# A change to a kernel

A Trainium2 kernel in raw Bass. Each change is traced through the code before it is run; then its result is given, and at the end why.

## The inputs

From the reference program:

~~~python
D_MODEL = 1024
BATCH = 1
SEQ = 2048
DEPTH = 1
CHUNK = 64
Q_BLOCK = 128
MLA_HEADS = 8
QK_NOPE_DIM = 64
QK_ROPE_DIM = 32
V_HEAD_DIM = 64
Q_LORA_RANK = 256
KV_LORA_RANK = 128
ROPE_THETA = 10000.0
ATTN_WIDTH = MLA_HEADS * V_HEAD_DIM
CONV_GROUPS = 8
CONV_DIM = D_MODEL // 2
CONV_WIDTH = 3
MIX_WIDTH = ATTN_WIDTH + CONV_DIM
IN_SIZES = (Q_LORA_RANK, KV_LORA_RANK, QK_ROPE_DIM, CONV_DIM, CONV_DIM, CONV_DIM)
IN_COLS = sum(IN_SIZES)
IN_OFFSETS = tuple(int(v) for v in np.cumsum(IN_SIZES)[:-1])
N_GROUPS = 4
EXPERTS_PER_GROUP = 8
N_EXPERTS = N_GROUPS * EXPERTS_PER_GROUP
TOP_K = 2
D_EXPERT = 256
DISPATCH_BLOCK = 128
N_MOD = 6
RMS_EPS = 1e-6
NEG_INF = -1e30
kernel_name = 'hymba_mla_shortconv_hmoe_adaln_block'
~~~

The reference program's inputs, by name, type and shape:

~~~text
x: float32 [1, 2048, 1024]
c: float32 [1, 1024]
positions: int32 [1, 2048]
w_ada: float32 [1, 1024, 6144]
b_ada: float32 [1, 6144]
norm1_g: float32 [1, 1024]
w_in: float32 [1, 1024, 1952]
q_norm_g: float32 [1, 256]
kv_norm_g: float32 [1, 128]
w_uq: float32 [1, 256, 768]
w_uk: float32 [1, 128, 512]
w_uv: float32 [1, 128, 512]
conv_w: float32 [1, 3, 512]
conv_b: float32 [1, 512]
attn_out_g: float32 [1, 512]
conv_out_g: float32 [1, 512]
w_out: float32 [1, 1024, 1024]
norm2_g: float32 [1, 1024]
w_router_group: float32 [1, 1024, 4]
b_router_group: float32 [1, 4]
w_router_expert: float32 [1, 1024, 32]
b_router_expert: float32 [1, 32]
w_exp_gate: float32 [1, 32, 1024, 256]
w_exp_up: float32 [1, 32, 1024, 256]
w_exp_down: float32 [1, 32, 256, 1024]
final_g: float32 [1024]
~~~

## The kernel

This version passes the check below. Parts that the changes do not touch are left out, as marked.

~~~python
import math
from contextlib import ExitStack
import numpy as np
import concourse.bass as bass
from concourse import mybir
P = 128
F32 = mybir.dt.float32
F32R = mybir.dt.float32r
BF16 = mybir.dt.bfloat16
I32 = mybir.dt.int32
ALU = mybir.AluOpType
ACT = mybir.ActivationFunctionType
# ... lines 13 to 15 left out
S = 2048
NT = S // P
# ... lines 18 to 20 left out
HEADS = 8
NOPE = 64
ROPE = 32
QKD = NOPE + ROPE
VD = 64
# ... lines 26 to 28 left out
ATTN = HEADS * VD
# ... lines 30 to 38 left out
CAPB = CAP - P
# ... lines 40 to 43 left out
SM = 1.0 / math.sqrt(QKD)
# ... lines 45 to 83 left out
class Steps:
# ... lines 85 to 87 left out
    def __call__(self, ins, sem=None):
# ... lines 89 to 92 left out
    def wait(self):
        if self.last is not None:
            n = self.count[self.last.name]
            self.eng.wait_ge(self.last, n if self.it is None else self.it * self.per[self.last.name] + n)
    def enter(self, it, per):
        self.it, self.per, self.base, self.last = it, {s.name: n for s, n in per.items()}, dict(self.count), None
    def leave(self, trips):
        self.wait()
        for k, n in self.count.items():
            made = n - self.base.get(k, 0)
            assert made == self.per.get(k, 0), (k, made)
            self.count[k] = n + made * (trips - 1)
# ... lines 105 to 131 left out
def project(nc, T, st):
    with ExitStack() as ctx:
        sb = lambda name, shape, dt=F32: ctx.enter_context(nc.sbuf_tensor(name, shape, dt))
        sem = lambda name: st["done_sems"].append(ctx.enter_context(nc.semaphore(name))) or st["done_sems"][-1]
        cst, cols, modc, csil, g1row, g2row, fgrow, cs, qn, kvn, KR, mix_dram, mod_dram = (st[k] for k in (
            "cst", "cols", "modc", "csil", "g1row", "g2row", "fgrow", "cs", "qn", "kvn", "KR", "mix_dram", "mod_dram"))
# ... lines 138 to 156 left out
        bank = ctx.enter_context(nc.psum_tensor("pbank", [P, 8, 512], F32))
# ... lines 158 to 171 left out
        dve_step = sem("dve_step0")
# ... lines 173 to 176 left out
        def at(n):
            return slice(n * 512, (n + 1) * 512)
        def made(n, user):
            return n * NU + USERS.index(user) + 1
        def slice_made(S):
            return made(S // SLICES, SLICE_USER[S % SLICES])
        def half_of(n, user):
            return bank[:, 4 + (made(n, user) - 1) % 4]
# ... lines 185 to 193 left out
        def _(sp):
# ... lines 195 to 201 left out
            def load_slice(S):
# ... lines 203 to 207 left out
                else:
                    h = ROPE // 2
                    sp.dma_start(wraw[:, j, :, 0:NOPE + ROPE], w_in[:, :, KR_COL - NOPE:KR_COL + ROPE]).then_inc(ld_w[j], 16)
                    sp.dma_start(wraw[:, j, :, QKD:QKD + h], w_in[:, :, KR_COL + h:KR_COL + ROPE]).then_inc(ld_w[j], 16)
                    sp.dma_start(wraw[:, j, :, QKD + h:P], w_in[:, :, KR_COL:KR_COL + h]).then_inc(ld_w[j], 16)
# ... lines 213 to 232 left out
            sp.dma_start(wuq[:, :, 0:HEADS * QKD], q).then_inc(ld_up, 16)
            sp.dma_start(wuq[:, :, HEADS * QKD:], q[:, :, 0:QKD]).then_inc(ld_up, 16)
            for w, name, more in ((wuk, "w_uk", 1), (wuv, "w_uv", 2)):
                src = T[name].rearrange("l p n -> p (l n)")
                sp.dma_start(w[:, 0:HEADS * NOPE], src).then_inc(ld_up, 16)
                sp.dma_start(w[:, HEADS * NOPE:], src[:, 0:more * NOPE]).then_inc(ld_up, 16)
# ... lines 239 to 257 left out
        def _(po):
            def load_half(h, j):
                first, ks = 2 * D + h * LATE_W, slice(j * KD // 2, (j + 1) * KD // 2)
# ... lines 261 to 286 left out
        def _(pe):
            ones = cst[:, C_ONE:C_ONE + P]
            def turn(n, k):
                if n * KD + k >= 4:
                    pe.wait_ge(hf_done, n * KD + k - 3)
                for q in range(GT):
                    ins = pe.transpose(bank[:, k % 4, q * P:(q + 1) * P], xt[:, q, k * P:(k + 1) * P],
                                       cst[:, C_ID:C_ID + P])
                ins.then_inc(turned, 1)
            def free_half(n, user):
                U = made(n, user) - 1
# ... lines 298 to 323 left out
            pe.transpose(bank[:, 7, 0:R_ALL], prow[0:R_ALL, :], cst[0:R_ALL, C_ID:C_ID + R_ALL]
                         ).then_inc(cols_turned, 1)
            for j in range(2):
                pe.wait_ge(acc_ready, j + 1)
                for k in range(KD):
                    ins = pe.matmul(bank[:, 6, j * KD + k:j * KD + k + 1], acc[:, j, k * P:(k + 1) * P],
# ... lines 330 to 348 left out
        def _(ve):
            V = Steps(ve, dve_step)
# ... lines 351 to 354 left out
            def angles(n):
                posf, turn = cs[:, at(n)], turns[:]
                if n == 0:
                    ve.wait_ge(ld_pos, 16)
                V.wait()
                V(ve.tensor_copy(posf, posi[:, at(n)]))
                V.wait()
                V(ve.tensor_scalar(posf, posf, cst[:, C_FREQ:C_FREQ + 1], None, ALU.mult))
                V.wait()
                V(ve.tensor_scalar(turn, posf, 1 / TWO_PI, cst[:, C_TURN:C_TURN + 1], ALU.mult, ALU.add))
                V.wait()
                V(ve.tensor_scalar(turn, turn, ROUND, ROUND, ALU.add, ALU.subtract))
                for part in (PI_1, PI_2, PI_3, PI_4):
                    V.wait()
                    V(ve.scalar_tensor_tensor(posf, turn, -part, posf, ALU.mult, ALU.add))
                V.wait()
                V(ve.tensor_scalar(posf, posf, cst[:, C_PHASE:C_PHASE + 1], PI_IN, ALU.add, ALU.min))
                V.wait()
                V(ve.tensor_scalar(posf, posf, -PI_IN, None, ALU.max), angle_ready)
            def signs(n):
                ve.wait_ge(sines_done, n + 1)
                V(ve.tensor_scalar(cs[:, at(n)], cs[:, at(n)], cst[:, C_SIGN:C_SIGN + 1], None, ALU.mult))
                V.wait()
                V(ve.memset(cs[0:64, at(n)], 1.0))
            def x_means(n):
                if n < NG:
                    ve.wait_ge(x_squared, GT * (n + 1))
                    V.wait()
                    V(ve.tensor_scalar(sr[:], ss[:], 1 / D, EPS, ALU.mult, ALU.add))
                    V.wait()
# ... lines 385 to 392 left out
            def inverse(n, user, j, width):
                ve.wait_ge(product_done, made(n, user))
                V.wait()
                V(ve.tensor_scalar(rq[:, j], half_of(n, user), 1 / width, EPS, ALU.mult, ALU.add), dve_read)
                V.wait()
                V(ve.reciprocal(rq[:, j], rq[:, j]), inverse_ready)
            def gate_in(n, g):
                ve.wait_ge(product_done, made(n, f"c{g}"))
                ve.wait_ge(*read_by(n, f"u{g}"))
                V.wait()
                V(ve.tensor_copy(z[:, 0:TAPS - 1], halo[:, g]))
                V(ve.tensor_tensor(z[:, TAPS - 1:], half_of(n, f"c{g}"), uc[:], ALU.mult), dve_read)
                V.wait()
# ... lines 406 to 408 left out
                for i in (1, 0):
                    V.wait()
                    V(ve.scalar_tensor_tensor(t3[:], z[:, i:i + 512], tap(i), t3[:], ALU.mult, ALU.add))
            def gate_out(n, g):
                ve.wait_ge(product_done, made(n, f"b{g}"))
                if n * NCH + g >= 2:
                    ve.wait_ge(conv_stored[g % 2], 16 * ((n * NCH + g) // 2))
                V.wait()
                V(ve.tensor_tensor(conv[:, g % 2], half_of(n, f"b{g}"), t3[:], ALU.mult), conv_done)
            def late_half(h, j):
# ... lines 419 to 422 left out
                for k in range(j * KD // 2, (j + 1) * KD // 2):
                    V.wait()
# ... lines 425 to 430 left out
            V(ve.tensor_copy(cols[:, 0:R_ALL], bank[:, 7, 0:R_ALL]))
            V(ve.memset(halo[:], 0.0))
            ve.wait_ge(silu_done, 1)
            for j in range(2):
                a, w = acc[:, j, 0:D], wada[j]
                ve.wait_ge(ld_wada[j], 16)
                V.wait()
                V(ve.tensor_scalar(a, w[:, 0:D], csil[:, 0:1], None, ALU.mult))
                for k in range(1, KD):
                    V.wait()
# ... lines 441 to 445 left out
            V.wait()
            V(ve.tensor_tensor(modc[:, 0:16], bank[:, 6, 0:16], cols[:, 0:16], ALU.add))
            V.wait()
# ... lines 449 to 455 left out
            for n in range(NG):
                for s in range(SLICES):
# ... lines 458 to 468 left out
                    if s == 3:
                        x_means(n + 1)
                        ve.wait_ge(product_done, made(n, "kr"))
                        if n:
                            ve.wait_ge(conv_stored[1], 16 * n * NCH // 2)
                        V.wait()
                        V(ve.tensor_tensor(t4[64:128], half_of(n, "kr")[64:128], cs[64:128, at(n)], ALU.mult), dve_read)
# ... lines 476 to 484 left out
                    if s == 6:
                        ve.wait_ge(product_done, made(n, "fold"))
# ... lines 487 to 494 left out
        def _(act):
            A = Steps(act, silu_done)
            def split_slice(S):
                if S < NG * SLICES:
# ... lines 499 to 501 left out
                    A(act.activation(whi[:, S % 3], wraw[:, S % 2], ACT.Copy), whi_done)
            def squares(n, tiles):
                if n < NG:
# ... lines 505 to 507 left out
                    for q in tiles:
                        A.wait()
                        A(act.activation(xsq, xt[:, q], ACT.Square, accum_out=ss[:, q:q + 1]), x_squared)
            def root_x(n):
                if n < NG:
                    act.wait_ge(x_mean, n + 1)
                    A(act.activation(rx[:], sr[:], ACT.Sqrt), x_root)
                    if n:
                        A.wait()
                        for q in range(GT):
                            A(act.activation(xt[:, q], xt[:, q], ACT.Identity, scale=rx[:, q:q + 1]), x_scaled)
            def copy_in(n, k):
                if n < NG:
# ... lines 521 to 523 left out
                    A(act.activation(hf[:, k % 2], bank[:, k % 4], ACT.Identity, scale=modc[:, 8 + k:9 + k],
                                     bias=modc[:, k:k + 1]), hf_done)
                    if n >= 2 and k == 0:
                        act.wait_ge(product_done, made(n - 2, USERS[-1]))
                    A.wait()
                    A(act.activation(hhi[:, n % 2, k], hf[:, k % 2], ACT.Copy), hi_done)
            def evacuate(n, user, to, j):
                act.wait_ge(product_done, made(n, user))
                A(act.activation(to, half_of(n, user), ACT.Copy))
                if n and j == 0:
                    act.wait_ge(product_done, made(n - 1, "sumkv"))
                    act.wait_ge(*read_by(n - 1, f"c{NCH - 1}"))
                A(act.activation(sq[:, j], half_of(n, user), ACT.Square), act_read)
            def root(n, j):
                act.wait_ge(inverse_ready, 2 * n + j + 1)
                A(act.activation(rq[:, j], rq[:, j], ACT.Sqrt), scale_ready)
            def copy_u(n, g):
                act.wait_ge(product_done, made(n, f"u{g}"))
                act.wait_ge(product_done, made(n, "sumq"))
                if n or g:
                    act.wait_ge(*read_by(n if g else n - 1, f"c{g - 1 if g else NCH - 1}"))
                A(act.activation(uc[:], half_of(n, f"u{g}"), ACT.Copy), act_read)
            act.wait_ge(ld_small, 16 * 11)
            A(act.activation(csil[:], ccol, ACT.Silu), silu_done)
# ... lines 548 to 555 left out
            for n in range(NG):
                for s in range(SLICES):
# ... lines 558 to 563 left out
                    if s == 2:
                        act.wait_ge(angle_ready, n + 1)
                        A(act.activation(cs[:, at(n)], cs[:, at(n)], ACT.Sin), sines_done)
                        evacuate(n, "kv", kvn[:, at(n)], 2)
                        squares(n + 1, (2, 3))
                    if s == 3:
                        root_x(n + 1)
                    if s in (4, 7, 10, 13):
                        copy_u(n, (s - 4) // 3)
                    if s == 5:
                        root(n, 0)
                    if s == 6:
                        root(n, 1)
                    if 0 <= s - TURN_AFTER - 1 < KD:
                        copy_in(n + 1, s - TURN_AFTER - 1)
GQ = 4
GROUPS = NT // GQ
STEP_OF = [(g, kt) for g in range(GROUPS) for kt in range(GQ * (g + 1))]
STEPS_HEAD = len(STEP_OF)
CHUNK_OF = [(i, n) for i in range(NT) for n in range(i // GQ + 1)]
assert len(CHUNK_OF) == STEPS_HEAD
AHEAD = 20
LEAD = 1
TILE_END = [CHUNK_OF.index((i, i // GQ)) for i in range(NT)]
SPREAD = [TILE_END[GQ * (g + 1) - 1] + 2 - AHEAD for g in range(GROUPS)]
SPREAD_AT = {m % STEPS_HEAD: (g, m < 0) for g, m in enumerate(SPREAD)}
MAXIMA_AHEAD = sum(c < AHEAD for c in TILE_END)
GROUPS_AHEAD = sum(m < 0 for m in SPREAD)
PART_AT = {2 + 3 * c: c for c in range(8)}
KEYS_AFTER, QUERIES_SPLIT_AFTER, QUERIES_REST_AFTER = 1, 2, 3
V_PARTS = NT // 4
LAG = 2
# ... lines 596 to 602 stand in the diff
    with ExitStack() as ctx:
        sb = lambda name, shape, dt=F32: ctx.enter_context(nc.sbuf_tensor(name, shape, dt))
        sem = lambda name: ctx.enter_context(nc.semaphore(name))
        cst, cols, cs, qn, kvn, KR, mix_dram = (st[k] for k in (
            "cst", "cols", "cs", "qn", "kvn", "KR", "mix_dram"))
        Qhi, Qlo = sb("Qhi", [P, 2, S], F32R), sb("Qlo", [P, 2, S], F32R)
        Khi, Klo = sb("Khi", [P, 2, S], F32R), sb("Klo", [P, 2, S], F32R)
# ... lines 610 to 616 stand in the diff
        wuq, wuk, wuv = (st[k] for k in ("wuq", "wuk", "wuv"))
        wq, wk = sb("wq", [P, 2, KQ, P]), sb("wk", [P, 2, NOPE])
        cmax, nmax = sb("cmax", [P, 2, 4]), sb("nmax", [P, NT])
        bank = ctx.enter_context(nc.psum_tensor("tbank", [P, 8, 512], F32))
        scores, plain, outp, made, spread = bank[:, 0:2], bank[:, 2:4], bank[:, 4:6], bank[:, 6], bank[:, 7]
        rope_ready, rows_act, rope_rest, filled = (sem(n) for n in ("rope_ready", "rows_act", "rope_rest", "filled"))
        weights_ready, made_done, vmade_done, made_dve, v_copied = (sem(n) for n in (
            "weights_ready", "made_done", "vmade_done", "made_dve", "v_copied"))
        ld_rows, exp_done = sem("ld_rows"), sem("exp_done")
        phi_done, plo_done, v_lowered = sem("phi_done"), sem("plo_done"), sem("v_lowered")
        khi_done, qf_ready, qhi_done, qlo_done = (sem(n) for n in ("khi_done", "qf_ready", "qhi_done", "qlo_done"))
        plain_done, plain_read, max_ready, diag_ready, spread_done, neg_copied = (sem(n) for n in (
            "plain_done", "plain_read", "max_ready", "diag_ready", "spread_done", "neg_copied"))
        scores_done, out_done, out_free, divided = (sem(n) for n in (
            "scores_done", "out_done", "out_free", "divided"))
        stored = [sem("on_stored0"), sem("on_stored1")]
        dve_step, passed_pool = sem("dve_step2"), st["passed_pool"]
        block = ctx.enter_context(nc.Block())
        def key_cols(i, n):
            return min(512, (i + 1) * P - n * 512)
        def first_tile(g, kt):
            return max(kt - GQ * g, 0)
        def step_of(ap, m):
            return ap[:, m % RING, first_tile(*STEP_OF[m]) * P:]
        def chunk_at(m):
            return (m + AHEAD) % STEPS_HEAD, m + AHEAD >= STEPS_HEAD
# ... lines 643 to 645 left out
        def _(sp):
            for k in range(2):
                sp.dma_start(qf[QKD:QKD + 1 + GQ, k], T["consts"][QKD:QKD + 1 + GQ, C_ROWS + k * 512:C_ROWS + (k + 1) * 512]
                             ).then_inc(ld_rows, 16)
            sp.sem_inc(stored[0], 32)
            sp.sem_inc(divided, 2)
# ... lines 652 to 654 left out
            with sp.Fori(0, HEADS // 2) as hp:
                for b in range(2):
                    for g in range(GROUPS):
                        sp.wait_ge(divided, hp * 2 * GROUPS + (b * GROUPS + g + 4))
                        for h in range(2):
                            sp.dma_start(mix_dram[VD * b:VD * (b + 1), bass.ds(hp, 1),
                                                  g * 512 + h * 256:g * 512 + (h + 1) * 256],
                                         on[h * VD:(h + 1) * VD, (g + 1) % 2:(g + 1) % 2 + 1]
                                         ).then_inc(stored[(g + 1) % 2], 16)
            sp.wait_ge(stored[0], 32 * (HEADS * GROUPS // 2 + 1))
            sp.wait_ge(stored[1], 32 * HEADS * GROUPS // 2)
        @block.tensor
        def _(pe):
            def make(c, b):
                n = c // 2
                if c % 2 == 0:
                    ins = pe.matmul(made[0:NOPE], wk[:, b], kvn[:, n * 512:(n + 1) * 512], start=True, stop=True)
                else:
                    for k in range(KQ):
                        ins = pe.matmul(made, wq[:, b, k], qn[:, k, n * 512:(n + 1) * 512],
                                        start=k == 0, stop=k == KQ - 1)
                ins.then_inc(made_done, 1)
            def make_values(v, pair, out=made):
                for j in range(4):
                    t = v * 4 + j
                    ins = pe.matmul(out[:, j * P:(j + 1) * P], kvn[:, t * P:(t + 1) * P],
                                    wuv[:, bass.ds(pair * 2 * VD, 2 * VD)], start=True, stop=True)
                ins.then_inc(vmade_done, 1)
            def plain_scores(chunk, b, seq):
                i, n = CHUNK_OF[chunk]
                w = key_cols(i, n)
                if not (isinstance(seq, int) and seq < 2):
                    pe.wait_ge(plain_read, seq - 1)
                pe.matmul(plain[:, chunk % 2, 0:w], Qhi[0:QKD, b, i * P:(i + 1) * P],
                          Khi[0:QKD, b, n * 512:n * 512 + w], start=True, stop=True).then_inc(plain_done, 1)
            def spread_maxima(g, head):
                pe.wait_ge(diag_ready, head * NT + GQ * (g + 1))
                if not (isinstance(head, int) and g == 0):
                    pe.wait_ge(neg_copied, head * GROUPS + g)
                pe.matmul(spread, onesr[:], diag[:, g % 2], start=True, stop=True).then_inc(spread_done, 1)
            pe.wait_ge(weights_ready, 1)
            for n in range(4):
                pe.matmul(bank[0:NOPE, n], wk[:, 0], kvn[:, n * 512:(n + 1) * 512], start=True, stop=True
                          ).then_inc(made_done, 1)
            for n in range(4):
                for k in range(KQ):
                    ins = pe.matmul(bank[:, 4 + n], wq[:, 0, k], qn[:, k, n * 512:(n + 1) * 512],
# ... lines 702 to 710 stand in the diff
                if i % GQ == 0 and n == 0:
# ... lines 712 to 718 stand in the diff
                j = first_tile(g, kt)
                out = scores[:, m % 2, j * P:512]
                q = slice(g * 512 + j * P, (g + 1) * 512)
                k = slice(kt * P, (kt + 1) * P)
                if kt == 0:
                    pe.wait_ge(neg_copied, head * GROUPS + (g + 1))
                if not (isinstance(head, int) and m < 2):
                    pe.wait_ge(exp_done, head * STEPS_HEAD + (m - 1))
                every = QKD + 1 + (GQ if kt >= GQ * g else 0)
                pe.matmul(out, Khi[0:every, b, k], Qhi[0:every, b, q], start=True, stop=False)
                pe.matmul(out, Klo[0:QKD, b, k], Qhi[0:QKD, b, q], start=False, stop=False)
# ... lines 730 to 736 stand in the diff
            pe.wait_ge(v_lowered, V_EARLY)
            for m in range(LEAD):
                score(m, 0, 0)
            def heads_values(v, kt, b):
                return v[:, kt, 2 * b:2 * b + 2].rearrange("p c d -> p (c d)")
            def value_low(m, b, first):
                g, kt = STEP_OF[m]
                last = kt == GQ * (g + 1) - 1
                pe.wait_ge(plo_done, first + (m + 1 + RING))
                ins = pe.matmul(outp[:, g % 2, first_tile(g, kt) * P:512], heads_values(VVhi, kt, b),
                                step_of(plo, m), start=False, stop=last)
                if last:
                    ins.then_inc(out_done, 1)
            pe.matmul(outp[:, 1].rearrange("p (a n) -> p a n", n=VD), onesr[:], VVhi[:, 0:512 // VD, 1], start=True, stop=False)
            with pe.Fori(0, HEADS // 2) as hp:
                for b in range(2):
                    head = hp * 2 + b
                    nxt = hp * 2 + (b + 1)
                    def value(m):
                        g, kt = STEP_OF[m]
                        pe.wait_ge(phi_done, hp * 2 * STEPS_HEAD + (b * STEPS_HEAD + m + 1))
                        if kt == 0:
                            pe.wait_ge(out_free, head * GROUPS + g)
                        if b == 0 and m == 0:
                            pe.wait_ge(v_lowered, hp * V_PARTS + V_EARLY)
                        if b == 0 and (g, kt) == (GROUPS - 1, 4 * V_EARLY):
                            pe.wait_ge(v_lowered, hp * V_PARTS + V_PARTS)
                        out = outp[:, g % 2, first_tile(g, kt) * P:512]
                        pe.matmul(out, heads_values(VVhi, kt, b), step_of(phi, m), start=kt == 0, stop=False)
                        pe.matmul(out, heads_values(VVlo, kt, b), step_of(phi, m), start=False, stop=False)
                    for m in range(STEPS_HEAD):
                        if m + LEAD < STEPS_HEAD:
                            score(m + LEAD, b, head)
                        else:
                            score(m + LEAD - STEPS_HEAD, 1 - b, nxt)
                        chunk, ahead = chunk_at(m)
                        i, n = CHUNK_OF[chunk]
                        if i % GQ == 0 and n == 0:
                            pe.wait_ge(qlo_done, (nxt if ahead else head) * 4 + (i // GQ + 1))
                        plain_scores(chunk, 1 - b if ahead else b, hp * 2 * STEPS_HEAD + (b * STEPS_HEAD + AHEAD + m))
                        if m in PART_AT:
                            c = PART_AT[m]
                            if b == 0 and c == 1:
                                pe.wait_ge(v_lowered, hp * V_PARTS + V_PARTS)
                            if c == 0:
                                pe.wait_ge(weights_ready, nxt + 1)
                                if b == 0:
                                    pe.wait_ge(rows_act, 16)
# ... lines 785 to 800 stand in the diff
                        value(m)
                        if m >= LAG:
                            value_low(m - LAG, b, hp * 2 * STEPS_HEAD + b * STEPS_HEAD)
                        else:
                            value_low(m - LAG + STEPS_HEAD, 1 - b, hp * 2 * STEPS_HEAD + (b - 1) * STEPS_HEAD)
                        if m in SPREAD_AT:
                            g, ahead = SPREAD_AT[m]
                            spread_maxima(g, nxt if ahead else head)
            for m in range(STEPS_HEAD - LAG, STEPS_HEAD):
                value_low(m, 1, (HEADS - 1) * STEPS_HEAD)
        @block.vector
        def _(ve):
            W = Steps(ve, dve_step)
            def weights(b, head):
                h = ROPE // 2
                at = head * QKD
                W(ve.tensor_copy(wq[:, b, :, 0:QKD], wuq[:, :, bass.ds(at, QKD)]))
                W(ve.tensor_copy(wq[:, b, :, QKD:QKD + h], wuq[:, :, bass.ds(at + (NOPE + h), h)]))
                W(ve.tensor_copy(wq[:, b, :, QKD + h:P], wuq[:, :, bass.ds(at + NOPE, h)]))
                W(ve.tensor_copy(wk[:, b], wuk[:, bass.ds(head * NOPE, NOPE)]), weights_ready)
            def part(c, b, head):
                n = c // 2
                at = slice(n * 512, (n + 1) * 512)
                if c % 2 == 0:
                    ve.wait_ge(khi_done, head * 4 + (n + 1))
                    W(ve.tensor_tensor(Klo[0:NOPE, b, at], made[0:NOPE], Khi[0:NOPE, b, at].bitcast(F32),
                                       ALU.subtract), made_dve)
                else:
                    ve.wait_ge(made_done, head * 8 + (c + 1))
# ... lines 830 to 839 stand in the diff
                w = key_cols(i, n)
                ve.wait_ge(plain_done, seq + 1)
                if last:
                    W(ve.memset(plain[0:64, chunk % 2, w - 64:w], -BIG))
                    W.wait()
                W(ve.tensor_reduce(cmax[:, i % 2, n:n + 1], plain[:, chunk % 2, 0:w], AX.X, ALU.max), plain_read)
                if last:
                    W.wait()
                    W(ve.tensor_reduce(nmax[:, i:i + 1], cmax[:, i % 2, 0:n + 1], AX.X, ALU.max, negate=True),
                      max_ready)
            def lower_values(v, pair, src=made):
                ve.wait_ge(v_copied, pair * V_PARTS + (v + 1))
                at = slice(v * 4, (v + 1) * 4)
                W(ve.tensor_tensor(VVlo[:, at, 0::2], src.rearrange("p (t c d) -> p t c d", c=2, d=VD),
                                   VVhi[:, at, 0::2].bitcast(F32), ALU.subtract), v_lowered)
            def divide(r, g, head):
                if r == 0:
                    ve.wait_ge(out_free, head * GROUPS + (g + 2))
                    W.wait()
                W(ve.reciprocal(rs[:, r * P:(r + 1) * P], raw[:, g % 2, 1, r * P:(r + 1) * P]))
                if r == 1:
                    p = (g + 1) % 2
                    ve.wait_ge(stored[p], (head * 2 + (g + 1) // 2) * 32)
                    W.wait()
                    W(ve.tensor_tensor(on[:, p], raw[:, g % 2, 0], rs[:], ALU.mult), divided)
            def rope_low(b):
                ve.wait_ge(rope_ready, b + 1)
                W(ve.tensor_tensor(Klo[NOPE:QKD, b], KR[NOPE:QKD], Khi[NOPE:QKD, b].bitcast(F32), ALU.subtract), rope_rest)
            weights(0, 0)
            W(ve.tensor_copy(onesr[:], cst[:, C_ONE:C_ONE + P]))
            rope_low(0)
            for n in range(4):
                at = slice(n * 512, (n + 1) * 512)
                ve.wait_ge(khi_done, n + 1)
                W(ve.tensor_tensor(Klo[0:NOPE, 0, at], bank[0:NOPE, n], Khi[0:NOPE, 0, at].bitcast(F32),
                                   ALU.subtract), made_dve)
            for n in range(4):
                at = slice(n * 512, (n + 1) * 512)
                ve.wait_ge(made_done, 4 + n + 1)
# ... lines 879 to 888 stand in the diff
                    if n == (2 if chunk < GQ else 3):
                        W.wait()
                        maximum(chunk, chunk)
# ... lines 892 to 898 stand in the diff
                    for m in range(STEPS_HEAD):
                        g, kt = STEP_OF[m]
                        maximum(chunk_at(m)[0], hp * 2 * STEPS_HEAD + (b * STEPS_HEAD + AHEAD + m))
                        if m == 0:
                            W.wait()
                            weights(1 - b, hp * 2 + (b + 1))
                        if PART_AT.get(m - KEYS_AFTER, 1) % 2 == 0:
                            part(PART_AT[m - KEYS_AFTER], 1 - b, hp * 2 + (b + 1))
                        if PART_AT.get(m, 0) % 2:
                            part(PART_AT[m], 1 - b, hp * 2 + (b + 1))
                        if (b, m - 1) in V_AT:
                            lower_values(V_AT.index((b, m - 1)), hp + b)
                        if m in DIVIDE_AT:
                            d, r = DIVIDE_AT[m]
                            divide(r, d, hp * 2 + (b - 1 if d == GROUPS - 1 else b))
                    if b == 0:
                        W.wait()
                W.leave(HEADS // 2)
            for r in range(2):
                divide(r, GROUPS - 1, HEADS - 1)
        @block.scalar
        def _(act):
            A = Steps(act, exp_done)
            def part(c, b, head):
                n = c // 2
                at = slice(n * 512, (n + 1) * 512)
                if c % 2 == 0:
                    act.wait_ge(made_done, head * 8 + (c + 1))
                    A(act.activation(Khi[0:NOPE, b, at], made[0:NOPE], ACT.Copy), khi_done)
                else:
                    act.wait_ge(qf_ready, head * 4 + (n + 1))
                    A(act.activation(Qhi[0:QKD, b, at], qf[0:QKD, n % 2], ACT.Copy), qhi_done)
            def copy_values(v, pair, src=made):
                act.wait_ge(vmade_done, pair * V_PARTS + (v + 1))
                A(act.activation(VVhi[:, v * 4:(v + 1) * 4, 0::2],
                                 src.rearrange("p (t c d) -> p t c d", c=2, d=VD), ACT.Copy), v_copied)
            def copy_maxima(g, b, head):
# ... lines 936 to 949 stand in the diff
            def mask_rows(b, g):
                for k, parts in enumerate((Khi, Qhi)):
                    A(act.activation(parts[below, b, g * 512:(g + 1) * 512], qf[below, k], ACT.Copy), rows_act)
            rope(0)
            for n in range(4):
                at = slice(n * 512, (n + 1) * 512)
                act.wait_ge(made_done, n + 1)
                A(act.activation(Khi[0:NOPE, 0, at], bank[0:NOPE, n], ACT.Copy), khi_done)
            act.wait_ge(ld_rows, 32)
            for n in range(4):
                part(2 * n + 1, 0, 0)
                if n < V_EARLY:
                    copy_values(n, 0, bank[:, V_EARLY_BANK[n]])
                mask_rows(0, n)
                v, k = (VVhi, VVlo)[n % 2], n // 2 * 2 + 1
                A(act.activation(v[:, :, k], cst[:, C_ONE:C_ONE + VD].unsqueeze(1).to_broadcast([P, NT, VD]), ACT.Copy,
                                 scale=1.0 - n % 2), filled)
            for k in (0, 2):
                A(act.activation(VVhi[:, NT - LAG:, k], cst[:, C_ONE:C_ONE + VD].unsqueeze(1).to_broadcast([P, LAG, VD]),
                                 ACT.Copy, scale=0.0), filled)
            A(act.activation(plo[:, RING - LAG:].rearrange("p r (a n) -> p (r a) n", n=P),
                             cst[:, C_ONE:C_ONE + P].unsqueeze(1).to_broadcast([P, LAG * 4, P]), ACT.Copy, scale=0.0), filled)
            rope(1)
            for g in range(GROUPS_AHEAD):
                copy_maxima(g, 0, 0)
            for n in range(4):
                mask_rows(1, n)
            act.wait_ge(rope_rest, 2)
            with act.Fori(0, HEADS // 2) as hp:
                for b in range(2):
                    for m in range(STEPS_HEAD):
                        g, kt = STEP_OF[m]
                        j = first_tile(g, kt)
                        act.wait_ge(scores_done, hp * 2 * STEPS_HEAD + (b * STEPS_HEAD + m + 1))
# ... lines 984 to 991 stand in the diff
                            part(PART_AT[m - QUERIES_SPLIT_AFTER], 1 - b, hp * 2 + (b + 1))
                        if (b, m - 1) in V_AT:
                            copy_values(V_AT.index((b, m - 1)), hp + b)
# ... lines 995 to 1001 stand in the diff
                at = slice(n * 512, (n + 1) * 512)
                hold(po, qhi_done, head * 4 + (n + 1), passed_pool)
                po.tensor_tensor(Qlo[0:QKD, b, at], qf[0:QKD, n % 2], Qhi[0:QKD, b, at].bitcast(F32), ALU.subtract
                                 ).then_inc(qlo_done, 1)
            def diagonal(i, head):
                hold(po, max_ready, head * NT + (i + 1), passed_pool)
                po.tensor_scalar(diag[:, i // GQ % 2, i % GQ * P:(i % GQ + 1) * P], cst[:, C_ID:C_ID + P],
                                 nmax[:, i:i + 1], None, ALU.mult).then_inc(diag_ready, 1)
            def prob_low(m, count):
                hold(po, exp_done, count, passed_pool)
                po.tensor_tensor(step_of(plo, m), step_of(probs, m), step_of(phi, m).bitcast(F32), ALU.subtract
                                 ).then_inc(plo_done, 1)
            for n in range(4):
                rest(n, 0, 0)
            po.wait_ge(qlo_done, 4)
            for i in range(MAXIMA_AHEAD):
                diagonal(i, 0)
            with po.Fori(0, HEADS // 2) as hp:
                for b in range(2):
                    for m in range(STEPS_HEAD):
                        prob_low(m, hp * 2 * STEPS_HEAD + (b * STEPS_HEAD + m + 1))
                        chunk, ahead = chunk_at(m)
                        if chunk in TILE_END:
                            diagonal(TILE_END.index(chunk), hp * 2 + (b + ahead))
                        if PART_AT.get(m - QUERIES_REST_AFTER, 0) % 2:
                            rest(PART_AT[m - QUERIES_REST_AFTER] // 2, 1 - b, hp * 2 + (b + 1))
def mix(nc, T, st):
    with ExitStack() as ctx:
        sb = lambda name, shape, dt=F32: ctx.enter_context(nc.sbuf_tensor(name, shape, dt))
# ... lines 1031 to 1046 left out
        bank = ctx.enter_context(nc.psum_tensor("mbank", [P, 8, 512], F32))
        sums, logit_bank, turn = bank[:, 0, 0:2], bank[:, 1, 0:NR], bank[:, 2:4]
        product = [bank[:, 4:6], bank[:, 6:8]]
# ... lines 1050 to 1077 left out
        def _(sp):
# ... lines 1079 to 1091 left out
            for n in range(NCH):
                sp.dma_start(wout[:, 2 * n:2 * n + 2], w_out[:, 2 * n:2 * n + 2]).then_inc(ld_wout[n], 16)
                if n == 1:
                    load_macc(0, slice(0, 2))
            load_x(0, 0)
            load_mixers(1, 1)
            load_macc(1, slice(2, 6))
            load_x(1, 1)
            load_macc(2, slice(6, 8))
# ... lines 1101 to 1279 left out
        def _(act):
# ... lines 1281 to 1286 left out
            def mixers_in(t, b):
                hold(act, ld_mixed[b], uses(t, b) + 16, passed)
                hold(act, conv_done, t - 1 if not isinstance(t, int) or t >= 2 else 0, passed)
                act.activation(mhi[:, b], mixed[:, b], ACT.Copy).then_inc(mhi_ready, 1)
# ... lines 1291 to 1295 left out
            def copy_x(t, b):
                act.wait_ge(x_turned, t + 1)
                act.activation(xT[:, b].rearrange("p k n -> p (k n)"), turn.rearrange("p a n -> p (a n)"), ACT.Copy
# ... lines 1299 to 1330 left out
def route(nc, T, st):
    with ExitStack() as ctx:
        sb = lambda name, shape, dt=F32: ctx.enter_context(nc.sbuf_tensor(name, shape, dt))
# ... lines 1334 to 1346 left out
        bank = ctx.enter_context(nc.psum_tensor("rbank", [P, 2, 512], F32))
        dve_step, less_best, group_exp, pair_less, pair_exp = (sem(n) for n in (
# ... lines 1349 to 1376 left out
        def _(ve):
            V = Steps(ve, dve_step)
            def do(ins, sem=None):
                V(ins, sem)
                V.wait()
# ... lines 1382 to 1424 left out
            before = bank[:, 0].rearrange("p (t e) -> p t e", t=NT)
# ... lines 1426 to 1428 left out
            do(ve.tensor_reduce(most[:], bank[:, 1, 0:NEXP], AX.X, ALU.max))
# ... lines 1430 to 1439 left out
        def _(pe):
            pe.wait_ge(both_ready, 1)
            pe.matmul(bank[:, 0], trib[:], both[:], start=True, stop=False)
            for j in range(1, NT):
                pe.matmul(bank[:, 0, j * NEXP:], oneb[:], both[:, 0:(NT - j) * NEXP], start=False, stop=j == NT - 1)
            for t in range(NT):
                ins = pe.matmul(bank[:, 1, 0:NEXP], oneb[:], both[:, t * NEXP:(t + 1) * NEXP],
                                start=t == 0, stop=t == NT - 1)
            ins.then_inc(ranked, 1)
def experts(nc, T, st):
    with ExitStack() as ctx:
        sb = lambda name, shape, dt=F32: ctx.enter_context(nc.sbuf_tensor(name, shape, dt))
# ... lines 1452 to 1466 left out
        cols_of = (slice(0, CAP), slice(CAP, 2 * CAP))
# ... lines 1468 to 1472 left out
        bank = ctx.enter_context(nc.psum_tensor("ebank", [P, 8, 512], F32))
        turn, gate, up, outa, outb = bank[:, 0:2], bank[:, 2], bank[:, 3], bank[:, 4:6], bank[0:CAPB, 6:8]
# ... lines 1475 to 1484 left out
        dve_step, dump_ready = sem("dve_step5"), sem("dump_ready")
# ... lines 1486 to 1555 left out
        def _(pe):
            n_rounds = load_rounds(pe)
            ident = cst[:, C_ID:C_ID + P]
            def turn_even(q, r, groups):
# ... lines 1560 to 1562 left out
                for g in groups:
                    pe.wait_ge(turn_act if g % 2 else turn_dve, r * (PAIRS * 3) + q * 3 + (1 + g // 2))
                    for j in range(2):
                        k = 2 * g + j
                        at = slice(k * P, (k + 1) * P)
# ... lines 1568 to 1607 left out
            with pe.Fori(0, n_rounds) as r:
                pe.wait_ge(ya_done, r * NEXP + 1)
                pe.wait_ge(yb_done, r * NEXP + 1)
                tokens, others = slice(0, 2 * NEXP), slice(2 * NEXP, MARKS * NEXP)
                for first, last, b, lo, at in ((0, P, 4, 0, tokens), (0, CAPB, 5, P, tokens), (CAPB, P, 5, P, tokens),
                                               (0, P, 6, 0, others), (0, CAPB, 7, P, others)):
                    pe.wait_ge(slots_ready, r * 2 + (1 if b == 4 else 2))
                    for j in range(NT * 2):
                        ins = pe.matmul(bank[first:last, b, at], inslot[:, j, lo:lo + last - first],
# ... lines 1617 to 1636 left out
        def _(ve):
# ... lines 1638 to 1641 left out
            def copy_even(q, r, g):
                ve.wait_ge(turned, r * (PAIRS * 6) + q * 6 + (g + 7))
                for j in range(2):
                    ins = copy_in(2 * g + j, slice(0, 2 * P), 2 * j * P, 2 * P)
                ins.then_inc(turn_dve, 1)
            def copy_odd(q, r):
                ve.wait_ge(turned, r * (PAIRS * 6) + q * 6 + 11)
                for j in range(4):
                    ins = copy_in(j, slice(2 * P, 3 * P), j * P, P)
# ... lines 1651 to 1685 left out
            with ve.Fori(0, n_rounds) as r:
                ve.wait_ge(table_summed, r * 5)
                ve.wait_ge(dve_step, r * TABLE_STEPS)
# ... lines 1689 to 1694 left out
                ve.tensor_scalar(rank[:], rank[:], float(-CAP), None, ALU.add).then_inc(dve_step, 1)
# ... lines 1696 to 1699 left out
                ve.wait_ge(dve_step, r * TABLE_STEPS + n)
                ve.wait_ge(table_summed, r * 5 + 1)
                ve.tensor_copy(tab_a[:, 0:2].rearrange("p k e -> p (k e)"), bank[:, 4, 0:2 * NEXP]).then_inc(dve_step, 1)
                ve.wait_ge(dve_step, r * TABLE_STEPS + 2)
# ... lines 1704 to 1706 left out
                for b in range(2):
                    half = slice(b * CAPB, (b + 1) * CAPB)
                    ve.tensor_copy(tab_c[half], bank[half, 5, 0:2 * NEXP].rearrange(
                        "p (k q c) -> p k q c", k=2, c=2)[:, :, :, b]).then_inc(dve_step, 1)
                ve.tensor_copy(tab_b[:, 0:2].rearrange("p k e -> p (k e)"), bank[0:CAPB, 5, 0:2 * NEXP]).then_inc(dve_step, 1)
                ve.wait_ge(dve_step, r * TABLE_STEPS + 4)
# ... lines 1713 to 1715 left out
                for j, (tab, psum, dump, row, dest, gate) in enumerate((
                        (tab_a, bank[:, 6], cst[:, C_DUMP:C_DUMP + NEXP], row_a, dest_a, gate_a),
                        (tab_b, bank[0:CAPB, 7], dump_b[:], row_b, dest_b, gate_b))):
                    tile, in_tile, mark = (tab[:, k] for k in range(3))
                    ve.wait_ge(table_summed, r * 5 + (4 + j))
                    ve.wait_ge(dve_step, r * TABLE_STEPS + n)
                    ve.tensor_copy(tab[:, 2:].rearrange("p k e -> p (k e)"), psum[:, 2 * NEXP:MARKS * NEXP]
                                   ).then_inc(dve_step, 1)
                    n += 1
                    ve.wait_ge(dve_step, r * TABLE_STEPS + n)
                    ve.wait_ge(yb_done if j else ya_done, r * NEXP + 1)
                    ve.tensor_tensor(gate[:], tab[:, 3], tab[:, 4], ALU.add).then_inc(dve_step, 1)
                    ve.scalar_tensor_tensor(row[:], mark, 0.0, dump, ALU.is_equal, ALU.mult).then_inc(dve_step, 1)
                    ve.wait_ge(dve_step, r * TABLE_STEPS + (n + 2))
                    ve.tensor_tensor(gate[:], gate[:], tab[:, 5], ALU.add).then_inc(dve_step, 1)
                    ve.tensor_tensor(row[:], row[:], in_tile, ALU.add).then_inc(dve_step, 1)
                    n += 4
                    ve.wait_ge(dve_step, r * TABLE_STEPS + n)
# ... lines 1734 to 1760 left out
        def _(act):
# ... lines 1762 to 1765 left out
            def copy_even(q, r, g):
                act.wait_ge(turned, r * (PAIRS * 6) + q * 6 + (g + 7))
                for j in range(2):
                    ins = copy_in(2 * g + j, slice(0, 2 * P), 2 * j * P, 2 * P)
                ins.then_inc(turn_act, 1)
            def copy_odd(q, r):
                act.wait_ge(turned, r * (PAIRS * 6) + q * 6 + 12)
                for j in range(4):
                    ins = copy_in(4 + j, slice(2 * P, 3 * P), j * P, P)
                ins.then_inc(turn_act, 1)
            def split_down(q, b, r):
                act.wait_ge(down_b, r * NEXP + q * 2 + (b + 1))
                hold(act, ld_wd[b], r * (PAIRS * 16) + q * 16 + 16, passed)
                act.activation(dhi[:, b], wd[:, b], ACT.Copy).then_inc(dhi_ready, 1)
# ... lines 1780 to 1803 left out
        sb = lambda name, shape, dt=F32: ctx.enter_context(nc.sbuf_tensor(name, shape, dt))
# ... lines 1805 to 1856 left out
def program(nc, T, out):
    with ExitStack() as whole:
# ... lines 1859 to 1867 left out
        st["passed"], st["passed_pool"] = (whole.enter_context(nc.semaphore(n)) for n in ("passed", "passed_pool"))
        with ExitStack() as mixers:
            left = tensor(mixers)
            st["cs"] = left("cs", [P, S])
            st["wuq"] = left("wuq", [P, KQ, (HEADS + 1) * QKD])
            st["wuk"], st["wuv"] = left("wuk", [P, (HEADS + 1) * NOPE]), left("wuv", [P, (HEADS + 2) * VD])
# ... lines 1874 to 1898 left out
~~~

## The check

Each version is built for the chip and then run in the instruction-level simulator with its race detector on. The run must end, and the outputs must be finite and agree with the reference within bounds. A version can fail by a data race, a semaphore race, a deadlock, NaN or inf, wrong values, a read of memory that it has not written, or a refusal by the build. The simulator fills memory that was never written with NaN and refuses most reads of bytes that still belong to an earlier tile.

## Change 1, to the kernel above

~~~diff
--- before.py
+++ after.py
@@ -596,7 +596,7 @@
 RING = 4
 V_AT = [(1, STEPS_HEAD - NT + 4 * (v + 1) + LAG) if v < V_PARTS - 1 else (0, LAG + 1) for v in range(V_PARTS)]
 V_EARLY = V_PARTS - 1
-V_EARLY_AFTER, V_EARLY_BANK = (1, 2, 5), (0, 1, 4)
+V_EARLY_BANK = (0, 1, 4)
 DIVIDE_AT = {m: (g, r) for g, steps in ((GROUPS - 1, (6, 7)), (0, (12, 13)), (1, (18, 19)), (2, (29, 30)))
              for r, m in enumerate(steps)}
 def attend(nc, T, st):
@@ -610,7 +610,7 @@
         VVhi, VVlo = sb("VVhi", [P, NT, 4, VD], F32R), sb("VVlo", [P, NT, 4, VD], F32R)
         phi, plo = sb("phi", [P, RING, 512], F32R), sb("plo", [P, RING, 512], F32R)
         probs = KR[:].rearrange("p (r n) -> p r n", r=RING)
-        qf, turned_q = sb("qf", [P, 2, 512]), sb("turned_q", [P, 512])
+        qf = sb("qf", [P, 2, 512])
         diag, onesr = sb("diag", [P, 2, 512], F32R), sb("onesr", [P, P], F32R)
         rs, on = sb("rs", [P, 256]), sb("on", [P, 2, 256])
         raw = sb("raw", [P, 2, 2, 256])
@@ -702,9 +702,12 @@
                                     start=k == 0, stop=k == KQ - 1)
                 ins.then_inc(made_done, 1)
             for v in range(V_EARLY):
-                pe.wait_ge(made_dve, V_EARLY_AFTER[v])
+                if v < 2:
+                    pe.wait_ge(made_dve, v + 1)
+                else:
+                    pe.wait_ge(qf_ready, 1)
                 make_values(v, 0, bank[:, V_EARLY_BANK[v]])
-            pe.wait_ge(made_dve, 6)
+            pe.wait_ge(made_dve, 4)
             pe.wait_ge(rope_ready, 1)
             for chunk in range(AHEAD):
                 i, n = CHUNK_OF[chunk]
@@ -712,7 +715,7 @@
                     pe.wait_ge(qlo_done, i // GQ + 1)
                 plain_scores(chunk, 0, chunk)
                 if chunk - AHEAD in SPREAD:
-                    pe.wait_ge(made_dve, 8)
+                    pe.wait_ge(qf_ready, 4)
                     spread_maxima(SPREAD.index(chunk - AHEAD), 0)
             def score(m, b, head):
                 g, kt = STEP_OF[m]
@@ -730,7 +733,7 @@
                 pe.matmul(out, Khi[0:QKD, b, k], Qlo[0:QKD, b, q], start=False, stop=True
                           ).then_inc(scores_done, 1)
             pe.wait_ge(rows_act, 8)
-            pe.wait_ge(made_dve, 8)
+            pe.wait_ge(qf_ready, 4)
             pe.wait_ge(qlo_done, 4)
             pe.wait_ge(rope_rest, 1)
             pe.wait_ge(filled, 7)
@@ -785,16 +788,18 @@
                                     pe.wait_ge(rope_rest, 2)
                                     pe.wait_ge(v_lowered, hp * V_PARTS + V_EARLY)
                                 else:
-                                    pe.wait_ge(made_dve, nxt * 8)
+                                    pe.wait_ge(qf_ready, nxt * 4)
+                            elif c % 2:
+                                pe.wait_ge(made_dve, nxt * 4 + (c + 1) // 2)
                             else:
-                                pe.wait_ge(made_dve, nxt * 8 + c)
+                                pe.wait_ge(qf_ready, nxt * 4 + c // 2)
                             make(c, 1 - b)
                         if (b, m) in V_AT:
                             v = V_AT.index((b, m))
                             if v == 0:
-                                pe.wait_ge(made_dve, nxt * 8 + 8)
+                                pe.wait_ge(qf_ready, nxt * 4 + 4)
                             elif v == V_PARTS - 1:
-                                pe.wait_ge(made_dve, nxt * 8 + 1)
+                                pe.wait_ge(made_dve, nxt * 4 + 1)
                             else:
                                 pe.wait_ge(v_lowered, hp * V_PARTS + (V_PARTS + v))
                             make_values(v, hp + b)
@@ -830,10 +835,9 @@
                     ve.wait_ge(qlo_done, head * 4 + max(n - 1, 0))
                     W.wait()
                     W(ve.tensor_tensor(qf[0:QKD, n % 2], made[0:QKD], cs[0:QKD, at], ALU.mult))
-                    W(ve.tensor_tensor(turned_q[NOPE:QKD], made[QKD:P], cs[QKD:P, at], ALU.mult), made_dve)
+                    W(ve.tensor_tensor(made[NOPE:QKD], made[QKD:P], cs[QKD:P, at], ALU.mult))
                     W.wait()
-                    W(ve.tensor_tensor(qf[NOPE:QKD, n % 2], qf[NOPE:QKD, n % 2], turned_q[NOPE:QKD], ALU.add),
-                      qf_ready)
+                    W(ve.tensor_tensor(qf[NOPE:QKD, n % 2], qf[NOPE:QKD, n % 2], made[NOPE:QKD], ALU.add), qf_ready)
             def maximum(chunk, seq):
                 i, n = CHUNK_OF[chunk]
                 last = chunk == TILE_END[i]
@@ -879,10 +883,9 @@
                 ve.wait_ge(qlo_done, max(n - 1, 0))
                 W.wait()
                 W(ve.tensor_tensor(qf[0:QKD, n % 2], bank[0:QKD, 4 + n], cs[0:QKD, at], ALU.mult))
-                W(ve.tensor_tensor(turned_q[NOPE:QKD], bank[QKD:P, 4 + n], cs[QKD:P, at], ALU.mult), made_dve)
+                W(ve.tensor_tensor(bank[NOPE:QKD, 4 + n], bank[QKD:P, 4 + n], cs[QKD:P, at], ALU.mult))
                 W.wait()
-                W(ve.tensor_tensor(qf[NOPE:QKD, n % 2], qf[NOPE:QKD, n % 2], turned_q[NOPE:QKD], ALU.add),
-                  qf_ready)
+                W(ve.tensor_tensor(qf[NOPE:QKD, n % 2], qf[NOPE:QKD, n % 2], bank[NOPE:QKD, 4 + n], ALU.add), qf_ready)
                 if 0 < n <= V_EARLY:
                     lower_values(n - 1, 0, bank[:, V_EARLY_BANK[n - 1]])
                 for chunk in range(AHEAD):
@@ -892,7 +895,7 @@
             rope_low(1)
             W.wait()
             with ve.Fori(0, HEADS // 2) as hp:
-                W.enter(hp, {dve_step: 2 * (3 + 4 + NT + GROUPS * 2), weights_ready: 2, made_dve: 16, qf_ready: 8,
+                W.enter(hp, {dve_step: 2 * (3 + 8 + NT + GROUPS * 2), weights_ready: 2, made_dve: 8, qf_ready: 8,
                              plain_read: 2 * STEPS_HEAD, max_ready: 2 * NT, divided: 2 * GROUPS,
                              v_lowered: V_PARTS})
                 for b in range(2):
@@ -936,14 +939,15 @@
                 act.wait_ge(spread_done, head * GROUPS + (g + 1))
                 A(act.activation(Qhi[QKD:QKD + 1, b, g * 512:(g + 1) * 512], spread[QKD:QKD + 1], ACT.Copy),
                   neg_copied)
-            def copy_out(g, head):
-                act.wait_ge(out_done, head * GROUPS + (g + 2))
-                act.wait_ge(divided, head * GROUPS + (g + 2))
-                for h in range(2):
-                    half = slice(h * VD, (h + 1) * VD)
-                    act.activation(raw[half, g % 2, 0], outp[0:VD, g % 2, h * 256:(h + 1) * 256], ACT.Copy)
-                    ins = act.activation(raw[half, g % 2, 1], outp[VD:P, g % 2, h * 256:(h + 1) * 256], ACT.Copy)
-                A(ins, out_free)
+            def copy_out(h, g, head):
+                if h == 0:
+                    act.wait_ge(out_done, head * GROUPS + (g + 2))
+                    act.wait_ge(divided, head * GROUPS + (g + 2))
+                half = slice(h * VD, (h + 1) * VD)
+                act.activation(raw[half, g % 2, 0], outp[0:VD, g % 2, h * 256:(h + 1) * 256], ACT.Copy)
+                ins = act.activation(raw[half, g % 2, 1], outp[VD:P, g % 2, h * 256:(h + 1) * 256], ACT.Copy)
+                if h == 1:
+                    A(ins, out_free)
             below = slice(QKD, QKD + 1 + GQ)
             def rope(b):
                 A(act.activation(Khi[NOPE:QKD, b], KR[NOPE:QKD], ACT.Copy), rope_ready)
@@ -984,8 +988,8 @@
                         act.wait_ge(plo_done, hp * 2 * STEPS_HEAD + (b * STEPS_HEAD + m + 1))
                         A(act.activation(step_of(phi, m), scores[:, m % 2, j * P:512], ACT.Exp), phi_done)
                         A(act.activation(step_of(probs, m), scores[:, m % 2, j * P:512], ACT.Exp), exp_done)
-                        if kt == LAG:
-                            copy_out((g - 1) % GROUPS, hp * 2 + (b if g else b - 1))
+                        if kt in (LAG, LAG + 1):
+                            copy_out(kt - LAG, (g - 1) % GROUPS, hp * 2 + (b if g else b - 1))
                         if PART_AT.get(m - KEYS_AFTER, 1) % 2 == 0:
                             part(PART_AT[m - KEYS_AFTER], 1 - b, hp * 2 + (b + 1))
                         if PART_AT.get(m - QUERIES_SPLIT_AFTER, 0) % 2:
@@ -995,7 +999,8 @@
                         if m - 1 in SPREAD_AT:
                             g, ahead = SPREAD_AT[m - 1]
                             copy_maxima(g, 1 - b if ahead else b, hp * 2 + (b + ahead))
-            copy_out(GROUPS - 1, HEADS - 1)
+            for h in range(2):
+                copy_out(h, GROUPS - 1, HEADS - 1)
         @block.gpsimd
         def _(po):
             def rest(n, b, head):
~~~

### Trace

1. The hunks in order.
- `V_EARLY_AFTER` is dropped and `V_EARLY_BANK` stays (0, 1, 4).
- SBUF `turned_q` is dropped.
- PE prologue: early values wait on `made_dve` 1, 2 and `qf_ready` 1. The wait before the plain scores goes from 6 to 4, and two waits at 8 become `qf_ready` 4.
- PE loop: the guards on `made` (bank 6) are split between `made_dve` and `qf_ready`.
- DVE `part`: the rotated product goes into `made[NOPE:QKD]` in PSUM and raises only `dve_step`.
- DVE prologue: the same in `bank[NOPE:QKD, 4 + n]`.
- `W.enter`: `dve_step` 3+8+NT+2·GROUPS, `made_dve` 8.
- `copy_out` is split by `h` over steps kt = 2 and 3, with a tail loop.

2. Operands of the new product. It reads PSUM partitions 96 to 127 and `cs[QKD:P]`, and writes PSUM partitions 64 to 95 as fp32. There is one PSUM tensor input and the start partitions are multiples of 32. The add takes `qf` (SBUF) and `made[NOPE:QKD]` (PSUM), again one PSUM input. The Trainium skill's PSUM page allows 4-byte VectorE writes and one PSUM tensor input, so both forms are legal. The only SBUF tensor input in each is single, so the two-quadrant hang does not apply.

3. Does the product destroy data still needed? The first op reads `made[0:QKD]`, partitions 0 to 95; the second overwrites 64 to 95 with no `W.wait()` between. This is a write after a read on one in-order engine. By the Vector page's model the first op leaves R[PSUM] at quadrant 0, while the second reads PSUM from quadrant 3. It is therefore held until every earlier Vector instruction has finished, and the first read is over before the write. How the race detector judges such a pair is not printed; other same-engine reuses in this kernel mostly carry a wait. This remains the one residual doubt.

4. The add reads what both products wrote. `W.wait()` stands before it and waits on the last step, now `dve_step` of the second product. The second product started after the first, and the write must have landed for its increment. The read after write is closed in both copies of the code.

5. Prologue banks. Keys use banks 0 to 3 and raise `made_dve` 1 to 4; queries use banks 4 to 7 and raise `qf_ready` 1 to 4.
- Early values v = 0, 1 write banks 0, 1 after `made_dve` 1, 2. Each of these follows `khi_done`, so the ScalarE read is over too.
- v = 2 writes bank 4 after `qf_ready` 1, whose instruction is the last reader of bank 4.
- Plain scores use banks 2, 3, freed by `made_dve` 4. The old value 6 also covered queries 0 and 1, but their results are guarded by `qlo_done, i // GQ + 1`. No bank is left uncovered.
- Spread uses bank 7 and waits `qf_ready` 4, the last access of bank 7. The dummy matmul into `outp[:, 1]`, bank 5, follows the same wait.

6. Could the prologue stop? SPREAD is TILE_END+2-20: tile 3 ends at chunk 3, giving -15, so chunk 5; tile 7 ends at chunk 11, giving chunk 13. PE at chunk 5 waits for `qf_ready` 4. DVE reaches that after n = 2 and maxima 0 to 3, which need `plain_done` 4. PE has issued chunks 0 to 5 by then, chunk 4 needing `qlo_done` 2. The n = 3 step needs `qlo_done` 2 as well. The maxima of later chunks come after the fourth `qf_ready`. No cycle.

7. Loop guards on bank 6, hp = 0, b = 0, nxt = 1.
- c = 0 at m = 2 waits `v_lowered` 3 and `rope_rest` 2. No earlier query used bank 6 except prologue n = 2, covered by `qf_ready` 4 before the loop.
- V part 3 at (0, 3) waits `made_dve` 4+1 = 5, the first key part of head 1.
- c = 1 at m = 5 waits `v_lowered` 4 and `made_dve` 5.
- c = 2 at m = 8 waits `qf_ready` 5, the add of c = 1.
- c = 3 waits `made_dve` 6; c = 6 waits `qf_ready` 7; c = 7 waits `made_dve` 8.

All values cover the previous user.

8. b = 1, nxt = 2. c = 0 waits `qf_ready` 8, which is head 1's fourth query. V_AT gives (1,30), (1,34), (1,38); v = 0 waits `qf_ready` 12, head 2's fourth query, produced after c = 7 at m = 23. At hp = 3, nxt = 8: c = 0 waits 32 and v = 0 waits 36; totals are 4 + 8·4 = 36. Met exactly.

9. Does waiting for the add rather than the product close a circle? The add's only wait is on DVE itself. The `qlo_done` wait stands before the first product, as earlier. n = 3 at m = 23 needs `rest(1)`, which Pool runs at m = 14. No new dependency on a later PE step appears.

10. Counts for `leave`. Per head on `dve_step`: weights 3, queries 4·2 = 8, memsets 16, reciprocals 8, total 35; the declaration gives 3+8+16+8 = 35. `made_dve`: 4 per head, 8 per trip. `qf_ready` 8. The assertion holds.

11. `copy_out` for hp = 0, b = 0. With g = 0, h = 0 falls at m = 2 and h = 1 at m = 3; each group has at least 4 steps, so both halves always run. PE emits the previous group's last `value_low` at m = 1, so `out_done` is there. `out_free` rises only after h = 1. PE's value(4), the first of g = 1, waits `out_free` 1. ScalarE at m = 3 needs the score issued in PE iteration 2 and `plo_done` 4, so it gets there without value(4).

12. Are the h = 0 copies ordered without an increment? ScalarE is strict FIFO by the PSUM page. `out_free` is attached to a later ACTIVATE, as it already was for the first three of four. DVE reads `raw` only after it. Between the halves PE cannot rewrite that `outp` bank, since its next group's kt = 0 wait needs the same `out_free`. PE writes the other bank meanwhile.

13. `raw` reuse and the divides. h = 0 waits `divided` head·4+g+2, group g-2's divide, and h = 1 follows it. Copies finish at ScalarE m = 3, 7, 15, 27; divides run at 6, 12, 18, 29. Copy 2 at m = 26 needs divide 0 from m = 13. No cycle. The tail calls h = 0 then h = 1 before the final divide.

14. Leftover names: no printed line uses `turned_q` or `V_EARLY_AFTER` in `attend` any more. SBUF use shrinks.

15. Weighing: counts, banks and the split copy all close. The riskiest access is the in-place write to `made[NOPE:QKD]`. It is closed towards PE by `qf_ready` on the add, towards the add by `W.wait()`, and towards the first product by engine order. A pass is expected, with a small chance that the detector objects to that last pair.

Verdict before the run: it passes the check (chance of passing: 80 in 100).

### Result

The version failed with a data race.

~~~text
RaceCondition: Single-core race (core 0)
WRITE(tbank) without proper synchronization with prior op READ(tbank) which is DVE instruction #571, but this WRITE is only synchronized with DVE instructions through #570.
Prior Instruction I-5855 : DVE TensorTensor wait:S[made_dve]>=4 out=[dt.float32@qf_set:[[1024, 96], [1, 512]]] in=[dt.float32@tbank_set+2048:[[4096, 96], [1, 512]], dt.float32@cs_set:[[2048, 96], [1, 512]]] op=AluOpType.mult  update:S[dve_step2]++1
Current Instruction I-5856 : DVE TensorTensor out=[dt.float32@tbank_set+264192:[[4096, 32], [1, 512]]] in=[dt.float32@tbank_set+395264:[[4096, 32], [1, 512]], dt.float32@cs_set+196608:[[2048, 32], [1, 512]]] op=AluOpType.mult  update:S[dve_step2]++1
~~~

## Trying a fix

Step 3 left exactly this pair as its doubt: #571 reads `bank[0:QKD, 4 + n]` at n = 0, the next write covers `bank[NOPE:QKD, 4 + n]` and knows DVE only through #570. A wait on #571's `dve_step` is needed, likewise in `part`.

~~~diff
--- before.py
+++ after.py
@@ -836,4 +836,5 @@
                     W.wait()
                     W(ve.tensor_tensor(qf[0:QKD, n % 2], made[0:QKD], cs[0:QKD, at], ALU.mult))
+                    W.wait()
                     W(ve.tensor_tensor(made[NOPE:QKD], made[QKD:P], cs[QKD:P, at], ALU.mult))
                     W.wait()
@@ -884,4 +885,5 @@
                 W.wait()
                 W(ve.tensor_tensor(qf[0:QKD, n % 2], bank[0:QKD, 4 + n], cs[0:QKD, at], ALU.mult))
+                W.wait()
                 W(ve.tensor_tensor(bank[NOPE:QKD, 4 + n], bank[QKD:P, 4 + n], cs[QKD:P, at], ALU.mult))
                 W.wait()
~~~

Each added `W.wait()` waits on the first product's own `dve_step`, so its read of partitions 64 to 95 is complete before the overwrite. It raises no semaphore, so the counts in `W.enter` stand, and it waits only on an earlier DVE instruction, so no cycle can form. The remaining risk is a second fault hidden behind the first, in the split `copy_out` or the bank guards; recounting those found none, so a pass is likely. Chance of passing: 90 in 100.

The patched version passed the check.

The run confirms that a `W.wait()` between the two products, in the prologue and in `part`, lets the whole change pass. It cures the fault, which is missing order between these two instructions. Both waits were tried in one run, so the need for the one in `part` was not tested alone; the patched version was not run on a chip.

## Why change 1 failed

The deciding rule is the race detector's: order on the engine does not order a write after a read of the same bytes between two VectorE instructions; a wait or an explicit drain must. Before the change the product went to `turned_q[NOPE:QKD]`, so the pair only shared reads of the bank.

On a chip the unpatched pair would likely have kept its order without the added waits. By the held model of the Trainium skill's VectorE page, the second product reads PSUM from quadrant 3 after a read from quadrant 0, so it starts only when earlier Vector instructions have finished. The page calls this a model, and the message shows that the race detector does not count such an order.

The trace in hindsight. Step 3 found the exact pair and left it open. It wrote "How the race detector judges such a pair is not printed" and left it as "the one residual doubt". Step 15 went wrong: it counted the pair as closed "towards the first product by engine order". That used a chip model to answer a check that runs with a race detector on.

The printed code showed the kernel's own practice. In `divide`, at `r == 0`, a `W.wait()` stands before the reciprocal that rewrites `rs`, last read by an earlier DVE multiply. `signs` waits between two DVE operations on `cs`. Step 1 had recorded that the separate buffer was dropped, which was the moment to ask for a wait.

The recounts that decide steps 7, 8, 10, 11 and 13 hold: `dve_step` 35 per head, `qf_ready` 36 in all, the V slots at 30, 34 and 38, and the copies at 3, 7, 15 and 27. The patched version adds waits and no increments, so these counts stand in it.

To carry over, when a scratch buffer is removed and a result is written in place over an operand of an earlier instruction, check that a wait or an explicit drain separates the last read of those bytes from the write even on one engine; the VectorE page's start rule may protect the chip but does not satisfy this race detector.
